# A change to a kernel

A Trainium2 kernel in Tile for eight cores. Each change is traced through the code before it is run; then its result is given, and at the end why.

## The inputs

From the reference program:

~~~python
D_MODEL = 1024
BATCH = 1
SEQ = 256
DEPTH = 2
N_META = 16
EPS = 1e-6
MASK_VALUE = -1e30
SWA_HEADS = 8
SWA_KV_HEADS = 2
SWA_HEAD_DIM = 64
SWA_WINDOW = 128
SWA_BLOCK = 128
MLA_HEADS = 8
MLA_Q_LORA = 384
MLA_KV_LORA = 256
MLA_NOPE_DIM = 64
MLA_ROPE_DIM = 32
MLA_V_DIM = 64
MLA_QUERY_BLOCK = 128
ROPE_THETA = 10000.0
ATTN_ALIGN = 128
ATTN_SPLITS = (SWA_HEADS * SWA_HEAD_DIM, SWA_KV_HEADS * SWA_HEAD_DIM, SWA_KV_HEADS * SWA_HEAD_DIM,
               MLA_Q_LORA, MLA_KV_LORA, MLA_ROPE_DIM)
ATTN_IN = sum(ATTN_SPLITS)
ATTN_MIX = SWA_HEADS * SWA_HEAD_DIM + MLA_HEADS * MLA_V_DIM
GLA_HEADS = 4
GLA_KEY_DIM = D_MODEL // 2
GLA_VALUE_DIM = D_MODEL
GLA_HEAD_K = GLA_KEY_DIM // GLA_HEADS
GLA_HEAD_V = GLA_VALUE_DIM // GLA_HEADS
GLA_GATE_RANK = 16
GLA_GATE_TAU = 16.0
GLA_CHUNK = 64
GLA_SPLITS = (GLA_KEY_DIM, GLA_KEY_DIM, GLA_VALUE_DIM, GLA_VALUE_DIM, GLA_GATE_RANK)
GLA_IN = sum(GLA_SPLITS)
PEER_N_KEYS = 128
PEER_EXPERTS = PEER_N_KEYS ** 2
~~~

The reference program's inputs, by name, type and shape, before any split over the cores:

~~~text
x: bfloat16 [1, 256, 1024]
meta_tokens: bfloat16 [16, 1024]
attn_norm: bfloat16 [1, 1024]
attn_w_in: bfloat16 [1, 1024, 1440]
mla_q_norm: bfloat16 [1, 384]
mla_w_uq: bfloat16 [1, 384, 768]
mla_kv_norm: bfloat16 [1, 256]
mla_w_ukv: bfloat16 [1, 256, 1024]
swa_sinks: bfloat16 [1, 8]
attn_w_out: bfloat16 [1, 1024, 1024]
gla_norm: bfloat16 [1, 1024]
gla_w_in: bfloat16 [1, 1024, 3088]
gla_w_gate: bfloat16 [1, 16, 512]
gla_b_gate: bfloat16 [1, 512]
gla_out_norm: bfloat16 [1, 256]
gla_w_out: bfloat16 [1, 1024, 1024]
ffn_norm: bfloat16 [2, 1024]
peer_w_query: bfloat16 [2, 1024, 1024]
peer_sub_keys: bfloat16 [2, 2, 128, 64]
peer_u: bfloat16 [2, 16384, 1024]
peer_v: bfloat16 [2, 16384, 1024]
final_norm: bfloat16 [1024]
~~~

## The kernel

This version passes the check below. Parts that the changes do not touch are left out, as marked.

~~~python
import ml_dtypes
import numpy as np
import concourse.bass as bass
from concourse import mybir
from concourse.kernels.custom_comms.mesh import tile_mesh_allgather_device, tile_mesh_alltoall_device
F32, BF, U32, I32 = mybir.dt.float32, mybir.dt.bfloat16, mybir.dt.uint32, mybir.dt.int32
KEEP = -129
ACT = mybir.ActivationFunctionType
ALU = mybir.AluOpType
AX = mybir.AxisListType
G = [list(range(8))]
EPS = 1e-6
NEG = -1e30
_ALL = ("core_a", "core_b", "hbm")
def input_shard_spec():
    return {
        "mla_w_uq": (None, None, _ALL),
        "mla_w_ukv": (None, None, _ALL),
        "swa_sinks": (None, _ALL),
        "gla_w_gate": (None, None, ("core_a", "core_b")),
        "gla_b_gate": (None, ("core_a", "core_b")),
        "gla_out_norm": (None, ("hbm",)),
        "peer_u": (None, _ALL, None),
        "peer_v": (None, _ALL, None),
    }
# ... lines 26 to 52 left out
def kernel(tc, ins, outs, dbg=None):
    nc = tc.nc
    V, S, P, GP = nc.vector, nc.scalar, nc.tensor, nc.gpsimd
# ... lines 56 to 58 left out
    def D(name, ap):
        if dbg is not None and name in dbg:
            GP.dma_start(out=dbg[name][tuple(slice(0, n) for n in ap.shape)], in_=ap)
    ET = mybir.EngineType
    with (tc.sbuf_pool(name="sb", bufs=1) as sb, tc.psum_pool(name="ps", bufs=1) as psp,
# ... lines 64 to 66 left out
        def enter(name):
            leave()
            cm = tc.tile_pool(name=name, bufs=1, reuse_waits="tile")
            stage.append(cm)
            cur[0] = cm.__enter__()
        def leave():
            if stage:
                stage.pop().__exit__(None, None, None)
                cur[0] = None
        PERS = {"tb", "gst0", "gst", "gv0", "gv", "identf", "iot", "ones", "onef", "epst", "wi", "wg_b", "wgf", "hT0", "h1", "h3",
                "p0h2", "p1h2", "p0xa", "glxa", "p1xa", "ue"}
        def t(shape, dt, name, tag=None, bufs=None):
            kw = {"tag": tag or name}
            if bufs:
                kw["bufs"] = bufs
            pool = sb if name in PERS or name.startswith(("un", "skr", "skT", "wq", "uT", "vt", "wout")) else cur[0]
            return pool.tile(shape, dt, name=name, **kw)
        def ps(shape, name, tag="mm", bufs=3, dt=F32):
            return psp.tile(shape, dt, name=name, tag=tag, bufs=bufs)
# ... lines 86 to 113 left out
        def grow(ap, n):
            nonlocal row
            GP.dma_start(out=gst[row:row + n, :], in_=ap)
            row += n
            return row - n
# ... lines 119 to 126 left out
        NG = row
# ... lines 128 to 151 left out
        def after(x, y):
            tc.add_manual_dep(x.ins, y.ins.name, mybir.DependencyInfo(mybir.DependencyClass.Sync, mybir.DependencyReason.DATA), reason="load pacing")
        class Loads:
            def __init__(self, gate, win=2):
                self.q = [gate] * win
            def go(self, out, in_):
                d = nc.sync.dma_start(out=out, in_=in_)
                g = self.q.pop(0)
                if g is not None:
                    after(d, g)
                self.q.append(d)
        def load_rows(L, dst, src, step, i0=0, i1=None):
            for i in range(i0, i1 or dst.shape[1], step):
                L.go(dst[:, i:i + step], src[i * 128:(i + step) * 128, :].rearrange("(a p) c -> p a c", p=128))
        class Tiles:
            def __init__(self, name, src):
                self.name, self.src, self.buf = name, src, {}
            def load(self, L, i0, i1):
                for i in range(i0, i1, 2):
                    b = self.buf[i // 2] = t([128, 2, 1024], BF, f"vt{self.name}{i}", tag=f"vt{i // 2}")
                    L.go(b[:], self.src[i * 128:(i + 2) * 128, :].rearrange("(a p) c -> p a c", p=128))
            def __getitem__(self, i):
                return self.buf[i // 2][:, i % 2, :]
        class Flip:
            def __init__(self, l, ne=0):
                self.ne, self.l, self.i, self.k = ne, l, 0, 0
                self.src = ins["peer_u"][l]
                self.un = Tiles(f"u{l}", self.src)
                self.uT = t([128, 16, 8, 128], BF, f"uT{l}", tag="uT")
                if ne:
                    self.ue = t([128, ne, 1024], BF, "ue")
                self.pp = {}
            def early(self, L, i0, i1):
                load_rows(L, self.ue, self.src, 2, i0, i1)
            def load(self, L, i0, i1):
                self.un.load(L, i0, i1)
            def turn(self, tag="tr", bufs=2):
                if self.i == 16:
                    return
                i = self.i
                self.i += 1
                src = self.ue[:, i] if i < self.ne else self.un[i]
                pp = self.pp[i] = ps([128, 8, 128], f"up{self.l}_{i}", tag=tag, bufs=bufs, dt=BF)
                for d in range(8):
                    P.transpose(pp[:, d, :], src[:, d * 128:(d + 1) * 128], idb)
            def take(self, eng="H"):
                if self.k == self.i:
                    return
                i = self.k
                self.k += 1
                pp = self.pp.pop(i)
                if eng == "H":
                    eng = "VA"[i % 2]
                if eng == "A":
                    S.copy(self.uT[:, i], pp[:])
                else:
                    V.tensor_copy(self.uT[:, i], pp[:])
            def step(self, n=1, eng="H"):
                for _ in range(n):
                    self.turn()
                    self.take(eng)
        def drain(g):
            for _ in g:
                pass
        bc = lambda ap, n: ap.unsqueeze(2).to_broadcast([128, ap.shape[1], n])
        r8 = lambda ap: ap.rearrange("p (r t) -> p r t", r=8)
        KT = ((0, 16), (16, 128), (144, 128))
        XS = (xm, xt0, xt1)
        warm = ps([128, 512], "warm", tag="wm", bufs=1)
        for i in range(40):
            P.matmul(warm[:, 0:128], ones[:], ones[:], start=True, stop=True)
        def fill(n):
            for _ in range(n):
                P.matmul(warm[:, 0:384], ones[:], tb[:, 0:384], start=True, stop=True)
# ... lines 226 to 249 left out
        def flip_x(j):
            c0, n = KT[j]
            pp = ps([128, 8, 128], f"xp{j}", tag="tr", bufs=2, dt=BF)
            for d in range(8):
                P.transpose(pp[:, d, 0:n], XS[j][:, d * 128:(d + 1) * 128], idb[0:n, 0:n])
            return xT[:, :, c0:c0 + n], pp[:, :, 0:n]
# ... lines 256 to 279 left out
        gvp = ps([128, 48], "gvp", dt=BF)
# ... lines 281 to 285 left out
        def whi(d):
            S.activation(wh[:, d, :], w12[:, d, :], ACT.Copy, scale=gv0[:, d:d + 1])
        def wlo(d):
            return V.scalar_tensor_tensor(wl[:, d, :], w12[:, d, :], gv0[:, d:d + 1], wh[:, d, :], ALU.mult, ALU.subtract)
# ... lines 290 to 304 left out
        lsp = ps([128, 2, 34], "lsp")
        P.matmul(lsp[:], onef[:], lsd[:], start=True, stop=True)
        kc_ = t([32, 34], F32, "krc")
        V.tensor_tensor(kc_[:], kb_[0:32, :], kb_[32:64, :], ALU.add)
# ... lines 309 to 318 left out
        x0 = flip_x(0)
        fill(8)
        V.tensor_copy(x2[0], x2[1])
        V.tensor_tensor(lsend[0:32, 5, 1, :], kc_[:], lsend[0:32, 5, 0, :], ALU.subtract)
# ... lines 323 to 328 left out
        tile_mesh_allgather_device(tc, lrx[:].rearrange("p r a b t -> p r (a b t)"), lsend[:].rearrange("p a b t -> p (a b t)"),
                                   "R p f -> S p R f", replica_groups=G)
        GP.iota(iot[:], pattern=[[1, 128], [0, 16]], base=0, channel_multiplier=0, allow_small_or_imprecise_dtypes=True)
        V.tensor_copy(*x0)
        fl0 = Flip(0)
        L0 = Loads(None, 2)
        fl0.load(L0, 0, 4)
        for d in range(3, 8):
            whi(d)
        p1 = ps([128, 272], "p1")
        for d in range(8):
# ... lines 340 to 342 left out
            if d == 3:
                fl0.step(1, "A")
            P.matmul(p1[:], wh[:, d, 0:128], xT[:, d, :], start=d == 0, stop=False)
            P.matmul(p1[:], wl[:, d, 0:128], xT[:, d, :], start=False, stop=d == 7)
        wout = t([128, 8, 1024], BF, "wout0", tag="wout")
        wsrc = ins["attn_w_out"][0].rearrange("(b h p) n -> b p h n", b=2, p=64)
        fl0.load(L0, 4, 10)
        for l in range(2):
            L0.go(sk_raw[l][:], ins["peer_sub_keys"][l].rearrange("a n k -> n a k"))
        for b in range(2):
            for c in (0, 4):
                L0.go(wout[b * 64:b * 64 + 64, c:c + 4], wsrc[b, :, c:c + 4, :])
        wq0 = t([128, 8, 1024], BF, "wq0", tag="wq")
        load_rows(L0, wq0, ins["peer_w_query"][0], 2, 0, 4)
        V.tensor_copy(uq[:, :, 96:112], uq[:, :, 80:96])
        V.tensor_copy(uq[:, :, 112:128], uq[:, :, 64:80])
        def window_values(j):
            c0, n = KT[j]
            pv = ps([128, 64], f"pv{j}", tag="acc", bufs=2)
            for d in range(8):
                P.matmul(pv[:], xT[:, d, c0:c0 + 128], wh[:, d, 128:192], start=d == 0, stop=False)
                P.matmul(pv[:], xT[:, d, c0:c0 + 128], wl[:, d, 128:192], start=False, stop=d == 7)
            (V.tensor_copy if j else S.copy)(vp[0:n, 0, j, 0:64], pv[0:n, :])
        fl0.step(1, "V")
        sinkf = t([128, 1], F32, "sinkf")
        V.tensor_copy(sinkf[:], sink[:])
        osend = t([128, 8, 2, 34], BF, "osend")
        MASK = {(0, 0): (528, 0, 16), (0, 1): (0, 0, 144), (0, 2): (144, 0, 256), (1, 0): (528, 0, 16), (1, 1): (400, 16, 128), (1, 2): (400, 144, 128)}
        QO = (1, 2, 0)
        class Head:
            def __init__(self, a, qT, kT):
                self.a, self.qT, self.kT = a, qT, kT
                self.osp = None
                self.pe, self.sm, self.sp, self.mxv = {}, {}, {}, {}
            def span(self, qi):
                return ((0, 16), (0, 144), (16, 256) if self.a == 0 else (0, 272))[qi]
            def scores(self, qi):
                q0, nq = KT[qi]
                k0, nk = self.span(qi)
                m0, mo_, mn = MASK[self.a, qi]
                sp = self.sp[qi] = ps([128, 272], f"s{qi}{self.a}")
                P.matmul(sp[0:nq, 0:nk], self.qT[:, q0:q0 + nq], self.kT[:, k0:k0 + nk], start=True, stop=False)
                P.matmul(sp[0:nq, mo_:mo_ + mn], idb[:, 0:nq], tb[:, 994 + m0:994 + m0 + mn], start=False, stop=True)
            def most(self, qi):
                nq, nk = KT[qi][1], self.span(qi)[1]
                mxv = self.mxv[qi] = t([128, 1], F32, f"mxv{qi}{self.a}")
                V.tensor_reduce(mxv[0:nq], self.sp[qi][0:nq, 0:nk], AX.X, ALU.max)
            def exps(self, qi):
                a, sp, mxv = self.a, self.sp[qi], self.mxv[qi]
                nq, nk = KT[qi][1], self.span(qi)[1]
                ngv = t([128, 1], F32, f"ngv{qi}{a}")
                if a == 0:
                    V.tensor_scalar(ngv[0:nq], mxv[0:nq], sinkf[0:nq], -1.0, ALU.max, ALU.mult)
                else:
                    V.tensor_scalar(ngv[0:nq], mxv[0:nq], -1.0, None, ALU.mult)
                sm = t([128, 2], F32, f"sm{qi}{a}")
                pe = t([128, 272], F32, f"pe{qi}{a}", tag="pe", bufs=6)
                S.activation(pe[0:nq, 0:nk], sp[0:nq, 0:nk], ACT.Exp, bias=ngv[0:nq], accum_out=sm[0:nq, 0:1])
                if a == 0:
                    S.activation(sm[0:nq, 1:2], sinkf[0:nq], ACT.Exp, bias=ngv[0:nq])
                self.pe[qi], self.sm[qi] = pe, sm
            def weights(self, qi):
# ... lines 405 to 412 left out
                if a == 0:
                    V.scalar_tensor_tensor(pe[0:nq, 0:nk], pe[0:nq, 0:nk], rs[0:nq], rx[0:nq, k0:k0 + nk], ALU.mult, ALU.mult)
                else:
                    V.tensor_scalar(pe[0:nq, 0:nk], pe[0:nq, 0:nk], rs[0:nq], None, ALU.mult)
            def flip(self, qi):
# ... lines 418 to 421 left out
                js = [j for j in range(3) if k0 <= KT[j][0] < k0 + nk]
                tp = ps([128, 3, 128], f"pt{qi}{a}", tag="tr", bufs=2)
                pt = t([128, 3, 128], F32, f"ptb{qi}{a}", tag="ptb", bufs=3)
                for j in js:
# ... lines 426 to 433 left out
            def values(self, qi, js, pt):
                if self.osp is None:
                    self.osp = ps([128, 272], f"osp{self.a}", tag="acc", bufs=2)
                q0, nq = KT[qi]
                for j in js:
                    n = KT[j][1]
                    P.matmul(self.osp[:, q0:q0 + nq], vp[0:n, self.a, j, :], pt[0:n, j, 0:nq], start=j == js[0], stop=j == js[-1])
            def out(self):
                hs = slice(self.a * 64, self.a * 64 + 64)
                orl = r8(self.osp[hs, 16:272])
                omt = r8(self.osp[hs, 0:16])
                S.copy(osend[hs, :, 0, 0:32], orl)
                S.copy(osend[hs, :, 0, 32:34], omt)
                V.tensor_tensor(osend[hs, :, 1, 0:32], orl, osend[hs, :, 0, 0:32], ALU.subtract)
                return V.tensor_tensor(osend[hs, :, 1, 32:34], omt, osend[hs, :, 0, 32:34], ALU.subtract)
        def up(w, i0, n, name):
            pp = ps([128, 272], name, tag="acc", bufs=2)
            for (c0, c1, s0, s1) in ((16, 272, 0, 32), (0, 16, 32, 34)):
                for i in range(n):
                    for a in range(2):
                        P.matmul(pp[:, c0:c1], w[:, i, :], lrx[:, :, i0 + i, a, s0:s1], start=i == 0 and a == 0, stop=i == n - 1 and a == 1)
            return pp
        rx = t([128, 272], F32, "rx")
        rxr = lrx[:, :, 6].rearrange("p r a t -> p r (a t)").bitcast(F32)
# ... lines 458 to 474 left out
        hd1 = Head(1, qbT, kbT)
        fill(2)
        hd0.scores(1)
        hd0.scores(2)
# ... lines 479 to 484 left out
        S.copy(vT[64:128, :], pk[64:128, :])
        fill(2)
        hd1.scores(1)
        hd0.most(0)
# ... lines 489 to 495 left out
        f1 = hd0.flip(1)
        fill(1)
        hd1.most(2)
        hd0.weights(2)
        fl0.step(1, "A")
        hd1.exps(2)
        hd1.scores(0)
        fill(3)
        f2 = hd0.flip(2)
        fill(2)
        hd1.most(0)
        hd0.weights(0)
        hd1.exps(0)
        f0 = hd0.flip(0)
        window_values(1)
        hd1.weights(1)
# ... lines 512 to 514 left out
        fl0.step(1, "V")
        for j, (c0, n) in enumerate(KT):
            pv = ps([128, 64], f"pvb{j}", tag="mm")
            P.transpose(pv[0:n, :], vT[64:128, c0:c0 + n], identf[64:128, 64:128])
            S.copy(vp[0:n, 1, j, 64:128], pv[0:n, :])
        g1 = hd1.flip(1)
        hd0.values(1, *f1)
        g2 = hd1.flip(2)
        hd0.values(2, *f2)
        hd0.values(0, *f0)
        hd0.out()
        g0 = hd1.flip(0)
        fill(1)
        hd1.values(1, *g1)
        hd1.values(2, *g2)
        hd1.values(0, *g0)
        sent = hd1.out()
        L2 = Loads(sent)
        load_rows(L2, wq0, ins["peer_w_query"][0], 2, 4)
        fl0.load(L2, 10, 12)
        wi = t([128, 8, 528], BF, "wi")
        wg_b = t([16, 128], BF, "wg_b")
        gwin = ins["gla_w_in"][0].rearrange("(a p) c -> p a c", p=128)
        def mid0(L):
            fl0.load(L, 12, 16)
            L.go(wi[:, :, 512:528], gwin[:, :, 3072:3088])
            L.go(wg_b[:], ins["gla_w_gate"][0])
            L.go(wi[:, :, 0:128], gwin[:, :, bass.ds(pid // 2 * 128, 128)])
        fill(3)
        orx = t([128, 8, 2, 34], BF, "orx")
        tile_mesh_alltoall_device(tc, orx[:].rearrange("p r a t -> p r (a t)"), osend[:].rearrange("p r a t -> p r (a t)"), replica_groups=G)
        skT = []
        for l in range(2):
            pp = ps([128, 128], f"skp{l}", dt=BF)
            P.transpose(pp[:], sk_raw[l][:].rearrange("p a k -> p (a k)"), idb)
            st = t([128, 256], F32, f"skT{l}")
            GP.memset(st[:], 0.0)
            S.copy(st[0:64, 0:128], pp[0:64, :])
            S.copy(st[64:128, 128:256], pp[64:128, :])
            skT.append(st)
        fl0.turn()
        fl0.turn()
        fl0.turn("mm", 3)
        fl0.take("V")
        fl0.take("A")
        fl0.take("A")
        h1 = t([128, 8, 34], F32, "h1")
        for dh in range(2):
            hp = ps([128, 4, 2, 34], f"h1p{dh}", tag="acc", bufs=2)
            for d in range(4):
                for h in range(8):
                    P.matmul(hp[:, d], wout[:, h, (dh * 4 + d) * 128:(dh * 4 + d + 1) * 128], orx[:, h], start=h == 0, stop=h == 7)
            ht = t([128, 4, 34], F32, f"h1t{dh}")
            V.tensor_tensor(ht[:], hT[:, dh * 4:dh * 4 + 4], hp[:, :, 0, :], ALU.add)
            V.tensor_tensor(h1[:, dh * 4:dh * 4 + 4], ht[:], hp[:, :, 1, :], ALU.add)
        fl0.turn()
        fl0.turn()
        fl0.turn("mm", 3)
        D("h1", h1[:])
        def norm(h, g0, name, nt, low=None, t0=0, tag=None):
            def tt(shape, dt, name_):
                return t(shape, dt, name_, tag=tag and tag + name_[len(name):])
            sq = tt([128, 8, nt], F32, name + "sq")
            S.activation(sq[:], h[:, :, t0:t0 + nt], ACT.Square)
            hg = tt([128, 8, nt], F32, name + "hg")
            V.tensor_tensor(hg[:], h[:, :, t0:t0 + nt], bc(gv[:, g0:g0 + 8], nt), ALU.mult)
            sd = tt([128, nt], F32, name + "sd")
            V.tensor_reduce(sd[:], sq[:].rearrange("p d t -> p t d"), AX.X, ALU.add)
            qh = ql = None
            if low is not None:
                qh = tt([128, 8, nt], BF, name + "qh")
                S.copy(qh[:], hg[:])
                if low:
                    ql = tt([128, 8, nt], BF, name + "ql")
                    V.tensor_tensor(ql[:], hg[:], qh[:], ALU.subtract)
            sp = ps([128, nt], name + "sp")
            P.matmul(sp[:], onef[:], sd[:], start=True, stop=True)
            ln = tt([128, nt], F32, name + "ln")
            S.activation(ln[:], sp[:], ACT.Ln, bias=epst[:], scale=1.0 / 1024)
            r = tt([128, nt], F32, name + "r")
            S.activation(r[:], ln[:], ACT.Exp, scale=-0.5)
            hi = tt([128, 8, nt], BF, name + "hi")
            norm.last = V.tensor_tensor(hi[:], hg[:], r[:].unsqueeze(1).to_broadcast([128, 8, nt]), ALU.mult)
            return qh, ql, r, hi
        def gather(hi, name, nt, xa=None):
            if xa is None:
                xa = t([128, 8, 8, nt], BF, name + "xa", tag="xa", bufs=2)[:]
            tile_mesh_allgather_device(tc, xa.rearrange("p r a t -> p r (a t)"), hi[:].rearrange("p a t -> p (a t)"), "R p f -> S p R f", replica_groups=G)
            return xa
        class Route:
            def __init__(self, l, gi, q, t0, n, R, mcol, scol):
                self.gi = gi
                self.l, self.k, self.q, self.t0, self.n, self.R, self.mcol, self.scol = l, f"p{l}g{gi}", q, t0, n, R, mcol, scol
            def tk(self, shape, dt, name, bufs=2):
                return t(shape, dt, self.k + name, tag="tk" + name, bufs=bufs)
            def first(self, s):
                R = self.R
                vals, ix, rep = self.tk([128, 2, 16], F32, "v"), self.tk([128, 3, 16], U32, "ix"), self.tk([128, 256], F32, "rep")
                sps = [s[0:R, p * 128:(p + 1) * 128] for p in range(2)]
                rps = [rep[0:R, p * 128:(p + 1) * 128] for p in range(2)]
                self.vals, self.ix = vals, ix
                for step in range(5):
                    for p in range(2):
                        sp, rp, lo, hi = sps[p], rps[p], vals[0:R, p, 0:8], vals[0:R, p, 8:16]
                        if step == 0:
                            V.max(lo, sp)
                        elif step == 1:
                            V.match_replace(rp, lo, sp, -3e38)
                        elif step == 2:
                            V.max(hi, rp)
                        elif step == 3:
                            V.max_index(ix[0:R, p, 0:8], lo, sp)
                        else:
                            V.max_index(ix[0:R, p, 8:16], hi, rp)
                        yield
                self.idr = self.tk([128, 2, 16, 16], BF, "idr")
                S.copy(self.idr[0:R], ix[0:R, 0:2, :].unsqueeze(3).to_broadcast([R, 2, 16, 16]))
            def second(self):
                R, vals, ix = self.R, self.vals, self.ix
                cand, best, rep2 = self.tk([128, 16, 16], F32, "c"), self.tk([128, 16], F32, "b"), self.tk([128, 256], F32, "rep")
                V.tensor_tensor(cand[0:R], vals[0:R, 0, :].unsqueeze(2).to_broadcast([R, 16, 16]),
# ... lines 636 to 669 left out
                yield
                with nc.allow_low_precision("one nonzero term of at most 127 in each sum"):
                    V.tensor_reduce(X[0:R], em[0:R].rearrange("p a j k -> p a k j"), AX.X, ALU.add)
                yield
# ... lines 674 to 686 left out
            def spread(self):
                R, n = self.R, self.n
                gp = ps([128, 3, 16], self.k + "gp")
                for v in range(3):
                    P.matmul(gp[:, v, 0:n], self.xe[0:R, v].rearrange("p a b -> p (a b)"), tb[0:R, self.scol:self.scol + n], start=True, stop=True)
                gs = self.tk([128, 3, 16], BF, "gs")
                V.tensor_copy(gs[:, :, 0:n], gp[:, :, 0:n])
# ... lines 694 to 702 left out
            def matrix(self):
                n = self.n
                ws = t([128, 8, 16, n], BF, self.k + "ws", tag=f"ws{n}")
                wsv = ws[:].rearrange("p s i t -> p t s i")
                for c in range(0, n, 4):
                    m = min(4, n - c)
                    wp = ps([128, 4, 128], f"{self.k}wp{c}", tag="tr", bufs=2)
                    for j in range(m):
                        P.matmul(wp[:, j, :], self.Bt[:, :, c + j], self.At[:, :, c + j], start=True, stop=True)
                    S.copy(wsv[:, c:c + m], wp[:, 0:m].rearrange("p t (s i) -> p t s i", s=8))
                    yield
                self.wr = t([128, 8, 16, n], BF, self.k + "wr", tag=f"wr{n}", bufs=2 if n == 16 else 1)
                tile_mesh_alltoall_device(tc, self.wr[:].rearrange("p s i t -> p s (i t)"), ws[:].rearrange("p s i t -> p s (i t)"), replica_groups=G)
            def room(self, rider=None):
                self.rider, self.w = rider, 8 * (self.n + (rider.n if rider else 0))
                self.wv = t([128, 16, self.w], BF, self.k + "wv")
                self.wo = self.wv[:, :, 0:8 * self.n].rearrange("p i (r t) -> p i r t", r=8)
                if rider:
                    rider.wo = self.wv[:, :, 8 * self.n:].rearrange("p i (r t) -> p i r t", r=8)
                self.ys = self.slab(f"ys{self.gi}", 8 * self.w)
            def slab(self, name, size=1152):
                return t([128, size], BF, self.k + name, tag=name)[:, 0:8 * self.w].rearrange("p (s a t) -> p s a t", s=8, a=8)
            def weigh(self, ga, c):
                n = self.n
                return V.tensor_tensor(self.wo[:, c:c + 8], ga[:, c:c + 8, :, self.t0:self.t0 + n], self.wr[:, :, c:c + 8, :].rearrange("p r i t -> p i r t"), ALU.mult)
            def down(self, vt, d0, d1, w0=0, w1=None):
                w1 = w1 or self.w
                for d in range(d0, d1, 2):
                    yp = ps([128, 2, w1 - w0], f"{self.k}yp{w0}_{d}", tag="acc", bufs=2)
                    for ih in (0, 8):
                        for e in range(2):
                            for i in range(ih, ih + 8):
                                P.matmul(yp[:, e], vt[i][:, (d + e) * 128:(d + e + 1) * 128], self.wv[:, i, w0:w1],
                                         start=e == 0 and i == 0, stop=e == 1 and i == 15, skip_group_check=True)
                        if ih:
                            a = 8 * self.n
                            if w0 < a:
                                b = min(a, w1) - w0
                                S.copy(self.ys[:, :, d:d + 2, 0:self.n].rearrange("p r d t -> p d r t"), yp[:, :, 0:b].rearrange("p d (r t) -> p d r t", r=8))
                            if w1 > a:
                                S.copy(self.ys[:, :, d:d + 2, self.n:].rearrange("p r d t -> p d r t"), yp[:, :, max(a - w0, 0):].rearrange("p d (r t) -> p d r t", r=8))
                        yield
            def send(self):
                self.yr = self.slab("yr", 1152 if self.l == 0 else 1024)
                tile_mesh_alltoall_device(tc, self.yr.rearrange("p s a t -> p s (a t)"), self.ys.rearrange("p s a t -> p s (a t)"), replica_groups=G)
            def total(self, h, h2):
                n, t0 = self.w // 8, self.t0
                sp = ps([128, 8, n], self.k + "sum")
                for rr in range(8):
                    P.matmul(sp[:], idb, self.yr[:, rr], start=rr == 0, stop=rr == 7)
                return V.tensor_tensor(h2[:, :, t0:t0 + n], h[:, :, t0:t0 + n], sp[:], ALU.add)
        def peer(l, h, nt, wq, fl, g0, late, after_v, fin=None):
            nm = f"p{l}"
            qh, ql, r, hi = norm(h, g0, nm + "n", nt, low=l == 0)
            xa = gather(hi, nm, nt)
            while fl.k < fl.i:
                fl.take()
            S.preload_act_table_set("gelu_apprx_tanh_and_others")
            parts = [qh, ql] if l == 0 else [qh]
            M0 = nt == 34
            ld = []
            if M0:
                ld.append(Loads(norm.last))
                mid0(ld[0])
            vt = Tiles(f"v{l}", ins["peer_v"][l])
            qp = ps([128, 8, nt], nm + "qp", tag="acc", bufs=2)
            for hh in range(8):
                k = 0
                for d in range(8):
                    for part in parts:
                        mm = P.matmul(qp[:, hh, :], wq[:, d, hh * 128:(hh + 1) * 128], part[:, d, :], start=k == 0, stop=k == 8 * len(parts) - 1)
                        k += 1
                if M0 and hh == 3:
                    vt.load(ld[0], 0, fl.i // 2 * 2)
            groups = [(0, 16, 128, 146, 128), (16, 16, 128, 146, 128)]
            if nt == 34:
                groups.append((32, 2, 16, 274, 144))
            rt = []
            for gi, (t0, n, R, mcol, scol) in enumerate(groups):
                q = t([128, 8, n], F32, f"{nm}q{gi}")
                V.tensor_tensor(q[:], qp[:, :, t0:t0 + n], r[:, t0:t0 + n].unsqueeze(1).to_broadcast([128, 8, n]), ALU.mult)
                rt.append(Route(l, gi, q[:].rearrange("p a b -> p (a b)"), t0, n, R, mcol, scol))
            A, B = rt[0], rt[1]
            M = rt[2] if nt == 34 else None
            fl.turn()
            sab = ps([128, 2, 256], nm + "sab", tag="acc", bufs=2)
            P.matmul(sab[:, 0, :], A.q, skT[l][:], start=True, stop=True)
            P.matmul(sab[:, 1, :], B.q, skT[l][:], start=True, stop=True)
            ga = t([128, 16, 8, nt], BF, nm + "ga")
            clock = [0.0, 1.0]
            vn = [2 * len(vt.buf)]
            def acts():
                for i in range(16):
                    ap_ = ps([128, 8, nt], f"{nm}ac{i}")
                    for d in range(8):
                        mm = P.matmul(ap_[:], fl.uT[:, i, d, :], xa[:, :, d, :], start=d == 0, stop=d == 7)
                    S.activation(ga[:, i], ap_[:], ACT.Gelu_apprx_tanh)
                    more = fl.i < 16
                    fl.step(1, "A")
                    clock[1] += 0.5 * more
                    if not ld:
                        ld.append(Loads(mm))
                    L = ld[0]
                    nv = fl.i // 2 * 2
                    if nv > vn[0]:
                        vt.load(L, vn[0], nv)
                        vn[0] = nv
                    yield
            if M:
                sm_ = ps([128, 256], nm + "sm", tag="acc", bufs=2)
                P.matmul(sm_[0:16, :], M.q, skT[l][:], start=True, stop=True)
            fl.take("A")
            fl.step(1, "A")
            act = acts()
            def run(main, *others, cost=0.25):
                live = list(others)
                for _ in main:
                    clock[0] += cost
                    for g in list(live):
                        if next(g, live) is live:
                            live.remove(g)
                        else:
                            clock[0] += cost
                    while clock[1] <= clock[0]:
# ... lines 827 to 833 left out
            if M:
                run(M.first(sm_), cost=0.02)
            run(A.spread(), cost=1.45 if M else 1.3)
            am = A.matrix()
            for _ in range(2):
# ... lines 839 to 841 left out
                clock[1] += 1.7
            drain(am)
            late[0](ld[0])
            run(B.second(), cost=0.3 if M else 0.34)
            A.room()
            B.room(M)
            late[1](A.weigh(ga, 0))
            bs = B.spread()
            next(bs)
            drain(act)
            A.weigh(ga, 8)
            drain(bs)
            av = A.down(vt, 0, 8)
            bm = B.matrix()
# ... lines 856 to 859 left out
            next(av)
            drain(bm)
            h2 = t([128, 8, nt], F32, nm + "h2")
            if M:
                drain(M.second())
                next(av)
                next(av)
                next(av)
                ms = M.spread()
                next(ms)
                drain(av)
                drain(ms)
                drain(M.matrix())
                A.send()
            else:
                drain(av)
                A.send()
            S.preload_act_table_set("natural_log_exp_and_others")
            B.weigh(ga, 0)
            B.weigh(ga, 8)
            bn = 8 * B.n
            bv = B.down(vt, 0, 4, 0, bn)
            if not M:
                next(bv)
                next(bv)
                next(bv)
                A.total(h, h2)
                f0 = fin(0, h2)
                next(f0)
                next(bv)
                next(f0)
            drain(bv)
            if M:
                M.weigh(ga, 0)
                M.weigh(ga, 8)
                drain(B.down(vt, 0, 4, bn))
            bv = B.down(vt, 4, 8)
            next(bv)
            if M:
                next(bv)
                A.total(h, h2)
                f0 = fin(0, h2)
                next(bv)
                next(f0)
            else:
                drain(f0)
            drain(bv)
            B.send()
            drain(f0)
            nf = after_v()
            if nf:
                nf.step(2)
                nf.turn()
            B.total(h, h2)
            if nf:
                nf.turn()
                fill(2)
            else:
                fill(5)
                drain(fin(1, h2))
            return h2
        wgf = t([16, 128], F32, "wgf")
        nxt = {}
        def late0(L):
            nxt["fl"] = Flip(1, 8)
            L.go(wi[:, :, 128:256], gwin[:, :, bass.ds(pid // 2 * 128 + 512, 128)])
            L.go(wi[:, :, 256:384], gwin[:, :, bass.ds(pid * 128 + 1024, 128)])
            L.go(wi[:, :, 384:512], gwin[:, :, bass.ds(pid * 128 + 2048, 128)])
        def late1(gate):
            L = Loads(gate)
            nxt["fl"].early(L, 0, 8)
            nxt["wout"] = t([128, 8, 1024], BF, "wout1", tag="wout")
            nxt["wq"] = t([128, 8, 1024], BF, "wq1", tag="wq")
            load_rows(L, nxt["wout"], ins["gla_w_out"][0], 2)
            load_rows(L, nxt["wq"], ins["peer_w_query"][1], 2)
        def after_v0():
            return nxt["fl"]
        enter("peer0")
        gxt = t([128, 2176], BF, "glxa", tag="xa", bufs=2)
        gxa = [gxt[:, 0:1024].rearrange("p (r a t) -> p r a t", r=8, a=8), gxt[:, 1024:2176].rearrange("p (r a t) -> p r a t", r=8, a=8)]
        def first_half(g, h):
            _, _, _, hi = norm(h, g_gl, "gna", 16, tag="p0n")
            yield
            yield
            gather(hi, "gla", 16, gxa[0])
        h2 = peer(0, h1, 34, wq0, fl0, g_f0, (late0, late1), after_v0, first_half)
        D("h2", h2[:])
        enter("gla")
        wout1 = nxt["wout"]
        _, _, _, hi = norm(h2, g_gl, "gn", 18, t0=16)
        gather(hi, "gl", 18, gxa[1])
        fl1 = nxt["fl"]
        fl1.take("A")
        V.tensor_copy(wgf[:], wg_b[:])
        rst = t([128, 272], F32, "rst")
        V.tensor_copy(rst[:], tb[:, 402:674])
        fl1.take("V")
        gps = {}
        for name, c0, n, tag in (("ggp", 512, 16, "mm"), ("gqp", 0, 128, "mm"), ("gkp", 128, 128, "mm"), ("gvp", 256, 128, "acc"), ("grp", 384, 128, "acc")):
            pp = ps([128, 8, 34], name, tag=tag, bufs=3 if tag == "mm" else 2)
            for d in range(8):
                P.matmul(pp[0:n, :, 0:16], wi[:, d, c0:c0 + n], gxa[0][:, :, d, :], start=d == 0, stop=False, skip_group_check=True)
            gps[name] = (pp, c0, n)
        def gproj(name):
            pp, c0, n = gps[name]
            for d in range(8):
                mm = P.matmul(pp[0:n, :, 16:34], wi[:, d, c0:c0 + n], gxa[1][:, :, d, :], start=False, stop=d == 7, skip_group_check=True)
            return pp, mm
        gp_, gmm = gproj("ggp")
        L1 = Loads(gmm)
        fl1.load(L1, 8, 16)
        g1 = t([16, 272], F32, "g1")
        V.tensor_copy(r8(g1[:, 16:272]), gp_[0:16, :, 0:32])
        S.copy(r8(g1[:, 0:16]), gp_[0:16, :, 32:34])
        qp, _ = gproj("gqp")
        zp = ps([128, 272], "gzp")
        P.matmul(zp[:], wgf[:], g1[:], start=True, stop=True)
        bg = gv[:, g_bg:g_bg + 1]
        az = t([128, 272], F32, "az")
        S.activation(az[:], zp[:], ACT.Abs, bias=bg)
        ez = t([128, 272], F32, "ez")
        S.activation(ez[:], az[:], ACT.Exp, scale=-1.0)
        lz = t([128, 272], F32, "lz")
        S.activation(lz[:], ez[:], ACT.Ln, bias=1.0)
        mz = t([128, 272], F32, "mz")
        V.tensor_scalar(mz[:], zp[:], bg, 0.0, ALU.add, ALU.min)
        fl1.turn()
        fl1.turn()
        fl1.take("V")
        fl1.take("A")
        la = t([128, 272], F32, "la")
        V.tensor_tensor(la[:], mz[:], lz[:], ALU.subtract)
        bcu = t([128, 272], F32, "bcu")
        V.tensor_tensor_scan(bcu[:], rst[:], la[:], 0.0, ALU.mult, ALU.add)
        kp, _ = gproj("gkp")
        vpp, _ = gproj("gvp")
        rp, _ = gproj("grp")
        fill(5)
        rc = t([128, 256], F32, "rc")
        V.tensor_scalar(r8(rc[:]), rp[:, :, 0:32], -80.0, None, ALU.max)
        CH = ((0, 16), (16, 64), (80, 64), (144, 64), (208, 64))
        vTb = t([128, 272], BF, "vTb")
        d2 = t([128, 272], F32, "d2")
        d1 = t([128, 272], F32, "d1")
        S.activation(d2[:], bcu[:], ACT.Exp, scale=-1.0 / 16)
        S.activation(d1[:], bcu[:], ACT.Exp, scale=1.0 / 16)
        S.copy(r8(vTb[:, 16:272]), vpp[:, :, 0:32])
        S.copy(r8(vTb[:, 0:16]), vpp[:, :, 32:34])
        er = t([128, 256], F32, "er")
        S.activation(er[:], rc[:], ACT.Exp, scale=-1.0)
        l1 = t([128, 256], F32, "l1")
        S.activation(l1[:], er[:], ACT.Ln, bias=1.0)
        kdb = t([128, 272], BF, "kdb")
        V.tensor_tensor(r8(kdb[:, 16:272]), kp[:, :, 0:32], r8(d2[:, 16:272]), ALU.mult)
        V.tensor_tensor(r8(kdb[:, 0:16]), kp[:, :, 32:34], r8(d2[:, 0:16]), ALU.mult)
        qd = t([128, 256], BF, "qd")
        V.scalar_tensor_tensor(r8(qd[:]), qp[:, :, 0:32], 128 ** -0.5, r8(d1[:, 16:272]), ALU.mult, ALU.mult)
        ktp = ps([64, 4, 128], "ktp", tag="tr", bufs=2, dt=BF)
        CT = (0, 16, 80, 144, 208)
        for n, c0 in enumerate(CT[:4]):
            P.transpose(ktp[:, n, :], kdb[:, c0:c0 + 64], idb)
        vch = t([64, 5, 128], BF, "vch")
        vtp = ps([64, 5, 128], "gvtp", tag="tr", bufs=2, dt=BF)
        for n, c0 in enumerate(CT):
            P.transpose(vtp[:, n, :], vTb[:, c0:c0 + 64], idb)
        atp = ps([64, 4, 64], "atp")
        for n in range(4):
            P.matmul(atp[:, n, :], kdb[:, 16 + n * 64:80 + n * 64], qd[:, n * 64:n * 64 + 64], start=True, stop=True)
        keT = t([64, 4, 128], BF, "keT")
        V.tensor_copy(keT[:], ktp[:])
# ... lines 1030 to 1033 left out
        V.tensor_tensor(atm[:], atp[:], tb[0:64, 674:738].unsqueeze(1).to_broadcast([64, 4, 64]), ALU.mult)
        fill(2)
        up_ = ps([128, 4, 128], "gup")
        for n, (c0, m) in enumerate(CH[:4]):
            P.matmul(up_[:, n, :], keT[0:m, n, :], vch[0:m, n, :], start=True, stop=True)
        sf = t([128, 4, 128], F32, "sf")
        sbf = t([128, 4, 128], BF, "sbf")
        for n in range(4):
            c0, m = CH[n]
            dec = d1[:, c0 + m - 1:c0 + m]
            if n == 0:
                V.tensor_copy(sf[:, 0, :], up_[:, 0, :])
# ... lines 1046 to 1049 left out
        V.scalar_tensor_tensor(r8(rg[:]), rp[:, :, 0:32], gv[:, g_on:g_on + 1], r8(sg[:]), ALU.mult, ALU.mult)
        fill(3)
        op_ = ps([128, 256], "gop", tag="tr", bufs=2)
        for n in range(4):
            P.matmul(op_[:, n * 64:n * 64 + 64], vch[:, n + 1, :], atm[:, n, :], start=n == 0, stop=False, skip_group_check=True)
        for n in range(4):
            fill(1 if n else 2)
            P.matmul(op_[:, n * 64:n * 64 + 64], sbf[:, n, :], qd[:, n * 64:n * 64 + 64], start=False, stop=n == 3, skip_group_check=True)
        osq = t([128, 256], BF, "osq")
        S.activation(osq[:], op_[:], ACT.Square)
        gsd = t([128, 8, 96], BF, "gsd")
        V.tensor_tensor(gsd[:, :, 0:32], r8(op_[:]), r8(rg[:]), ALU.mult)
        ssp = ps([128, 256], "gssp")
        P.matmul(ssp[:], ones[:], osq[:], start=True, stop=True)
        V.tensor_scalar(gsd[:, :, 32:96].bitcast(I32), r8(ssp[:].bitcast(I32)), KEEP, None, ALU.bitwise_and)
        grx = t([128, 8, 96], BF, "grx")
        tile_mesh_alltoall_device(tc, grx[:], gsd[:], replica_groups=G)
        fl1.turn()
        fl1.turn()
        fl1.take("A")
        fl1.turn()
        sb2 = t([128, 4, 32], F32, "sb2")
        sav = grx[:, :, 32:96].bitcast(F32).rearrange("p (h f) t -> p h f t", f=2)
        V.tensor_tensor(sb2[:], sav[:, :, 0, :], sav[:, :, 1, :], ALU.add)
        fl1.take("V")
        rol = t([128, 4, 32], F32, "rol")
        S.activation(rol[:], sb2[:], ACT.Ln, bias=epst[:], scale=1.0 / 256)
        ro = t([128, 4, 32], F32, "ro")
        S.activation(ro[:], rol[:], ACT.Exp, scale=-0.5)
        on = t([128, 8, 32], BF, "on")
        V.tensor_tensor(on[:].rearrange("p (h f) t -> p h f t", f=2), grx[:, :, 0:32].rearrange("p (h f) t -> p h f t", f=2),
                        ro[:].unsqueeze(2).to_broadcast([128, 4, 2, 32]), ALU.mult)
        fl1.take("V")
        fill(2)
        h3p = ps([128, 8, 32], "h3p", tag="acc", bufs=2)
        for d in range(8):
            for s in range(8):
                P.matmul(h3p[:, d, :], wout1[:, s, d * 128:(d + 1) * 128], on[:, s, :], start=s == 0, stop=s == 7)
        h3 = t([128, 8, 32], F32, "h3")
        V.tensor_tensor(h3[:], h2[:, :, 0:32], h3p[:], ALU.add)
        fl1.turn()
        fl1.turn()
        D("h3", h3[:])
        enter("peer1")
        def finish(g, h):
# ... lines 1095 to 1103 left out
            for d in range(8):
                if d == 4:
                    sp = ps([16, 1], nm + "sp", tag="tr", bufs=2)
                    P.matmul(sp[:], sd[:], onef[:, 0:1], start=True, stop=True)
                P.transpose(yp[d // 4][:, d % 4, :], hg[:, d, :], identf[:])
            ln, r = tt([16, 1], F32, "ln"), tt([16, 1], F32, "r")
            S.activation(ln[:], sp[:], ACT.Ln, bias=epst[0:16], scale=1.0 / 1024)
            S.activation(r[:], ln[:], ACT.Exp, scale=-0.5)
            yo = tt([16, 8, 128], BF, "yo")
            V.tensor_scalar(yo[:, 0:4], yp[0][:], r[:], None, ALU.mult)
            S.activation(yo[:, 4:8], yp[1][:], ACT.Copy, scale=r[:])
            yield
            yall = t([128, 8, 1024], BF, ("wout_y", "wq_y")[g], tag=("wout", "wq")[g])[0:16]
            tile_mesh_allgather_device(tc, yall, yo[:].rearrange("p a b -> p (a b)"), "R p f -> S p R f", replica_groups=G)
            nc.sync.dma_start(out=outs[0][0].rearrange("(r g p) f -> g p r f", g=2, p=16)[g], in_=yall)
        peer(1, h3, 32, nxt["wq"], fl1, g_f1, (lambda L: None,) * 2, lambda: None, finish)
        leave()
~~~

## The check

Each version is built for the chip and then run in the instruction-level simulator with its race detector on. The run must end, and the outputs must be finite and agree with the reference within bounds. A version can fail by a data race, a semaphore race, a deadlock, NaN or inf, wrong values, a read of memory that it has not written, or a refusal by the build. The simulator fills memory that was never written with NaN and refuses most reads of bytes that still belong to an earlier tile. Tile gives a tile its slot at its first write; tiles of one tag take their slots in the order in which the code first writes them, while other ready work may be reordered; a deadlock over slots is found when the kernel is built.

## Change 1, to the kernel above

~~~diff
--- before.py
+++ after.py
@@ -587,7 +587,7 @@
                 if low:
                     ql = tt([128, 8, nt], BF, name + "ql")
                     V.tensor_tensor(ql[:], hg[:], qh[:], ALU.subtract)
-            sp = ps([128, nt], name + "sp")
+            sp = ps([128, nt], name + "sp", tag="tr" if name == "gn" else "mm", bufs=2 if name == "gn" else 3)
             P.matmul(sp[:], onef[:], sd[:], start=True, stop=True)
             ln = tt([128, nt], F32, name + "ln")
             S.activation(ln[:], sp[:], ACT.Ln, bias=epst[:], scale=1.0 / 1024)
@@ -747,7 +747,7 @@
                 tile_mesh_alltoall_device(tc, self.yr.rearrange("p s a t -> p s (a t)"), self.ys.rearrange("p s a t -> p s (a t)"), replica_groups=G)
             def total(self, h, h2):
                 n, t0 = self.w // 8, self.t0
-                sp = ps([128, 8, n], self.k + "sum")
+                sp = ps([128, 8, n], self.k + "sum", tag="tr" if self.k == "p0g1" else "mm", bufs=2 if self.k == "p0g1" else 3)
                 for rr in range(8):
                     P.matmul(sp[:], idb, self.yr[:, rr], start=rr == 0, stop=rr == 7)
                 return V.tensor_tensor(h2[:, :, t0:t0 + n], h[:, :, t0:t0 + n], sp[:], ALU.add)
@@ -904,16 +904,15 @@
             else:
                 drain(f0)
             drain(bv)
+            drain(f0)
             B.send()
-            drain(f0)
             nf = after_v()
             if nf:
                 nf.step(2)
-                nf.turn()
+                half(3)
             B.total(h, h2)
             if nf:
-                nf.turn()
-                fill(2)
+                half(2)
             else:
                 fill(5)
                 drain(fin(1, h2))
@@ -931,7 +930,6 @@
             nxt["wout"] = t([128, 8, 1024], BF, "wout1", tag="wout")
             nxt["wq"] = t([128, 8, 1024], BF, "wq1", tag="wq")
             load_rows(L, nxt["wout"], ins["gla_w_out"][0], 2)
-            load_rows(L, nxt["wq"], ins["peer_w_query"][1], 2)
         def after_v0():
             return nxt["fl"]
         enter("peer0")
@@ -942,6 +940,15 @@
             yield
             yield
             gather(hi, "gla", 16, gxa[0])
+        gps = {}
+        GP5 = [("ggp", 512, 16, "mm"), ("gqp", 0, 128, "mm"), ("gkp", 128, 128, "mm"), ("gvp", 256, 128, "acc"), ("grp", 384, 128, "acc")]
+        def half(k):
+            for _ in range(k):
+                name, c0, n, tag = GP5.pop(0)
+                pp = ps([128, 8, 34], name, tag=tag, bufs=3 if tag == "mm" else 2)
+                for d in range(8):
+                    P.matmul(pp[0:n, :, 0:16], wi[:, d, c0:c0 + n], gxa[0][:, :, d, :], start=d == 0, stop=False, skip_group_check=True)
+                gps[name] = (pp, c0, n)
         h2 = peer(0, h1, 34, wq0, fl0, g_f0, (late0, late1), after_v0, first_half)
         D("h2", h2[:])
         enter("gla")
@@ -949,17 +956,14 @@
         _, _, _, hi = norm(h2, g_gl, "gn", 18, t0=16)
         gather(hi, "gl", 18, gxa[1])
         fl1 = nxt["fl"]
+        fl1.turn()
+        fl1.turn()
+        fl1.take("V")
         fl1.take("A")
         V.tensor_copy(wgf[:], wg_b[:])
         rst = t([128, 272], F32, "rst")
         V.tensor_copy(rst[:], tb[:, 402:674])
-        fl1.take("V")
-        gps = {}
-        for name, c0, n, tag in (("ggp", 512, 16, "mm"), ("gqp", 0, 128, "mm"), ("gkp", 128, 128, "mm"), ("gvp", 256, 128, "acc"), ("grp", 384, 128, "acc")):
-            pp = ps([128, 8, 34], name, tag=tag, bufs=3 if tag == "mm" else 2)
-            for d in range(8):
-                P.matmul(pp[0:n, :, 0:16], wi[:, d, c0:c0 + n], gxa[0][:, :, d, :], start=d == 0, stop=False, skip_group_check=True)
-            gps[name] = (pp, c0, n)
+        fl1.turn()
         def gproj(name):
             pp, c0, n = gps[name]
             for d in range(8):
@@ -967,12 +971,15 @@
             return pp, mm
         gp_, gmm = gproj("ggp")
         L1 = Loads(gmm)
-        fl1.load(L1, 8, 16)
+        fl1.load(L1, 8, 12)
+        load_rows(L1, nxt["wq"], ins["peer_w_query"][1], 2)
+        fl1.load(L1, 12, 16)
         g1 = t([16, 272], F32, "g1")
         V.tensor_copy(r8(g1[:, 16:272]), gp_[0:16, :, 0:32])
         S.copy(r8(g1[:, 0:16]), gp_[0:16, :, 32:34])
         qp, _ = gproj("gqp")
-        zp = ps([128, 272], "gzp")
+        fl1.take("V")
+        zp = ps([128, 272], "gzp", tag="tr", bufs=2)
         P.matmul(zp[:], wgf[:], g1[:], start=True, stop=True)
         bg = gv[:, g_bg:g_bg + 1]
         az = t([128, 272], F32, "az")
~~~

### Trace

1. The diff, in order.
   - `norm`: `sp` of the call named "gn" moves from PSUM tag `mm` (3 slots) to `tr` (2).
   - `Route.total`: `sum` of "p0g1" moves from `mm` to `tr`.
   - End of `peer`: `drain(f0)` goes before `B.send()`. `nf.turn()` becomes `half(3)`; the second `nf.turn()` and `fill(2)` become `half(2)`.
   - `late1`: the `wq1` load leaves.
   - `half` is new: the first-16-column projections into `gps`, moved out of stage "gla".
   - "gla" start: turns and takes are reordered, with one more turn.
   - `L1`: loads become un 8..12, then wq, then un 12..16.
   - One `fl1.take("V")` is added, and `gzp` moves to `tr`.

2. PSUM size. The printed tags are `mm` 3, `tr` 2, `acc` 2, `wm` 1: eight banks, unchanged. The tiles moved to `tr` are p0g1sum [128,8,18] F32 = 576 B, gnsp [128,18] = 72 B, and gzp [128,272] = 1088 B. Each fits in 2 KiB. All three are matmul outputs read by Vector or Scalar, which the Trainium skill's PSUM page allows.

3. Who is "gn" and who is "p0g1"? `peer` calls `norm` with "p0n" or "p1n", and `first_half` uses "gna", so only the 18-column call matches. `self.k` is `f"p{l}g{gi}"`, so only B of layer 0 matches. A's sum stays on `mm`.

4. Can the `mm` tag deadlock, with ggp, gqp and gkp holding all three slots from `half(3)`? They stay until `gproj` and their readers. Between them the code writes: p0g1sum (`tr`), gvp and grp (`acc`), gnsp (`tr`), the turns (default `tr`), gzp (`tr`). No `mm` tile is first written in that stretch. The "gna" norm used `mm`, but its `sp` was written at `next(f0)`, before `half`. The next printed `mm` tile is `atp`, after ggp is copied to `g1`. `gup` then needs gqp or gkp, and `qd` reads gqp before it. gkp is read by `kdb`. The three holdings are exactly what the moved tags make room for.

5. Can the `tr` tag deadlock? First writes run up1_0, up1_1, sum, gnsp, up1_2, up1_3, up1_4, gzp, up1_5, up1_6, ktp, gvtp. The one use of `step(2)` takes what it turns. sum gets a slot after take 0 or 1. gnsp has the other. up1_2 needs sum freed by B.total's add, which Vector reaches before anything needing up1_2; up1_3 needs gnsp freed by Scalar's Ln, placed before `take("A")`. up1_4 follows takes of 2 and 3. gzp needs one of the slots of 2, 3. up1_5 follows the added take of 4. up1_6 needs gzp freed: Abs on Scalar and `mz` on Vector are both written ahead of the turns. ktp and gvtp follow takes of 5 and 6. Each wait points backward in the code.

6. Can `acc` deadlock? gvp and grp take both slots in `half(2)`, after B.down's yp tiles were copied to `ys`. The next printed `acc` tile is h3p, after `vTb` reads gvp. `rg` also reads grp before it. No cycle.

7. Is an open accumulation group damaged? `half` clears its bank's bits by `start=d == 0` and writes columns 0:16; `gproj` writes 16:34 with `start=False`. The PSUM page says a matmul without `first_mm` overwrites where the bit is clear and adds where set, so columns 16:34 overwrite at d=0 and add after. The danger would be another `first_mm` in that bank; each of the five tiles owns its own bank until its readers finish, and matmuls of sum and gnsp go to `tr` banks.

8. Are `half`'s operands written first? gxa[0] is written by the "gla" gather. For layer 0, `next(f0)` runs once in the printed M branch; `drain(f0)` then runs through the second yield to the gather, now before `half(3)`. wi 512:528 and 0:128 come from `mid0`, 128:512 from `late0`. glxa and wi are in `PERS`, so the stage change leaves them alone. `half`, `gps` and `GP5` are bound before `peer(0)` is called. GP5 gives 3 + 2 entries; `peer(1)` has nf None and never calls it. The repeated `drain(f0)` there is over an exhausted generator.

9. Does the collective swap block? The gather reads `hi`, which depends on A's alltoall and total, not on B's send. B.send reads ys and needs the `yr` slot, freed by A.total, already written. All cores run the same order. The collective helpers' bodies are not printed, so their semaphores cannot be traced.

10. Turn counts. After `step(2)` i=k=2; two turns and two takes give 4,4; a turn gives 5; the added take gives k=5; two turns and takes 7,7. After the grx alltoall: turn 7, turn 8, take 7, turn 9, take 8, take 9, turn 10, turn 11: i=12. Indices below 8 read `ue`; 8 to 11 read un, and `fl1.load(L1, 8, 12)` precedes them. Turn 12 occurs in `peer(1)`, after the load of 12..16. No turn meets a missing buffer. Outstanding `tr` tiles at the end are 10 and 11, two slots, taken at the start of `peer(1)`.

11. wq1. The tile is created in `late1`, but its first write is now under L1. Its four loads cover all eight row blocks before `peer(1)` reads them. `wq_y` follows in the tag. wq0's last reader is layer 0's query projection. L1's gates are gmm, then DMAs two earlier, so the chain is acyclic.

12. Pacing in `peer(1)`: i starts one higher, so `more` holds for one activation fewer and acts can only run earlier. `nv = fl.i // 2 * 2` covers turned rows only, and 16 is reached by the drain. Part of `run` is left out, so its handling of an exhausted act is not visible.

13. Weighing. No certain fault was found. The riskiest access is `half`'s partial sums held through B.total and the norm; the retagging of sum, gnsp and gzp to `tr` closes it. Remaining doubt lies in the unseen helpers and pacing lines. The forecast is a pass.

Verdict before the run: it passes the check (chance of passing: 85 in 100).

### Result

The version passed the check.

## Why change 1 passed

A near version deadlocked:

~~~text
concourse.bass_interp.DeadlockException: Deadlock detected!
Tile p0nsp_958 (needed by I-959, InstMatmult from kernel.py::591) is waiting for a slot of tag 'tr' of pool 'ps' (bufs=2); all of that tag's slots are held by up0_7_915, up0_8_924.
If the tiles on a line above must be live at the same time, raise bufs= for their tag or give some of them another tag.
Core 0, ins I-961, InstActivation from kernel.py::593 deadlocked waiting for instruction I-959, InstMatmult from kernel.py::591 to complete in instruction I-961
Core 0, ins I-963, InstActivation from kernel.py::595 deadlocked waiting for instruction I-961, InstActivation from kernel.py::593 to complete in instruction I-963
[cut]
~~~

From that version to this one:

~~~diff
--- before.py
+++ after.py
@@ -588,5 +588,5 @@
                     ql = tt([128, 8, nt], BF, name + "ql")
                     V.tensor_tensor(ql[:], hg[:], qh[:], ALU.subtract)
-            sp = ps([128, nt], name + "sp", tag="tr", bufs=2)
+            sp = ps([128, nt], name + "sp", tag="tr" if name == "gn" else "mm", bufs=2 if name == "gn" else 3)
             P.matmul(sp[:], onef[:], sd[:], start=True, stop=True)
             ln = tt([128, nt], F32, name + "ln")
@@ -748,5 +748,5 @@
             def total(self, h, h2):
                 n, t0 = self.w // 8, self.t0
-                sp = ps([128, 8, n], self.k + "sum", tag="tr", bufs=2)
+                sp = ps([128, 8, n], self.k + "sum", tag="tr" if self.k == "p0g1" else "mm", bufs=2 if self.k == "p0g1" else 3)
                 for rr in range(8):
                     P.matmul(sp[:], idb, self.yr[:, rr], start=rr == 0, stop=rr == 7)
~~~

The break point is the tag choice in `norm`, `tag="tr" if name == "gn" else "mm"`. The near version put every norm's `sp` on `tr`. Its message names `p0nsp_958` waiting for a slot while `up0_7_915` and `up0_8_924` hold both.

Those come from the `fl0.turn()` calls after the h1 projection; the third goes to `mm`. Their copies stand in `while fl.k < fl.i:`, after `norm` and `gather`. By `"VA"[i % 2]`, tile 7's copy is Scalar's, behind the Ln that waits for `p0nsp`; tile 8's is Vector's, behind the multiply that needs `r`. So neither slot can be freed first: a cycle. The rule, from the message and the code, is that a tile may not wait for slots whose releases all stand, in their engines' order, behind its own readers or behind work that depends on those readers.

With the condition, "p0n" and "p1n" stay on `mm`. By the code "p1n" would meet the same fault on `tr`, with tiles 10 and 11 outstanding (not run).

Of the norms only "gn" needs `tr`, and of the sums only p0g1's: ggp, gqp and gkp hold all three `mm` slots then. Its slots are reachable, since `nf.step(2)` takes what it turns, and the p0g1 sum is read by B.total's add before anything that waits for it.

The trace in hindsight. The forecast was right. Steps 4 and 5 decided it: `mm` is full of ggp, gqp and gkp, and every `tr` wait points to an earlier release. Step 3 correctly limits the move to "gn" and "p0g1", but the trace did not ask what a general move to `tr` would do at "p0n" or "p1n", which is what the near run shows. Steps 9 and 12 rested on unseen helper and `run` lines. The pass settles both doubts for the simulator, not for the chip.

To carry over. When a shared helper's PSUM tile moves to another tag, check at each call which tiles hold that tag's slots and whether their releasing copies stand before or after the helper's own readers.
